# Index-phase transposes of inputs and queries split into 64-row halves over two PSUM banks, with the next layer's first input tiles evicted inside the output phase

A Trainium2 kernel in raw Bass, reviewed for correctness before it was run.

## The reference

~~~python
import numpy as np
import jax
import jax.numpy as jnp
from jax import lax
D_MODEL = 1024
BATCH = 1
SEQ = 2048
DEPTH = 2
DEC_BATCH = 8
DEC_SEQ = 8
PAST_LEN = 2048
PAGE_SIZE = 128
HEAD_DIM = 64
D_MIX = D_MODEL
H_SB = 6
H_DSA = 6
H_DSA_KV = 2
D_SB = H_SB * HEAD_DIM
D_DSA = H_DSA * HEAD_DIM
D_CONV = D_MIX - D_SB - D_DSA
D_DSA_KV = H_DSA_KV * HEAD_DIM
CONV_W = 3
N_IDX_HEADS = 8
IDX_DIM = 64
TOPK_MAX = 256
Q_BLOCK = 128
ROPE_THETA = 10000.0
LN_EPS = 1e-5
DN_ALPHA = (2 * DEPTH) ** 0.25
DN_BETA = (8 * DEPTH) ** -0.25
IN_SPLITS = (D_CONV, D_CONV, D_CONV, D_CONV,
             D_SB, D_SB, D_SB, D_SB,
             D_DSA, D_DSA_KV, D_DSA_KV, D_DSA,
             N_IDX_HEADS * IDX_DIM, IDX_DIM, N_IDX_HEADS)
D_IN = sum(IN_SPLITS)
kernel_name = 'hymba_conv_stickbreak_dsa_step'
def split_in(h):
    offs = np.cumsum(IN_SPLITS)[:-1].tolist()
    return jnp.split(h, offs, axis=-1)
def layer_norm(x, g, b):
    xf = x.astype(jnp.float32)
    mu = xf.mean(-1, keepdims=True)
    var = jnp.square(xf - mu).mean(-1, keepdims=True)
    y = (xf - mu) * lax.rsqrt(var + LN_EPS) * g.astype(jnp.float32) + b.astype(jnp.float32)
    return y.astype(x.dtype)
def rope(x, pos):
    half = x.shape[-1] // 2
    inv_freq = jnp.float32(ROPE_THETA) ** (-jnp.arange(half, dtype=jnp.float32) / half)
    ang = pos.astype(jnp.float32)[:, None] * inv_freq[None, :]
    cos = jnp.cos(ang)[:, None, :]
    sin = jnp.sin(ang)[:, None, :]
    xf = x.astype(jnp.float32)
    x1, x2 = xf[..., :half], xf[..., half:]
    return jnp.concatenate([x1 * cos - x2 * sin, x2 * cos + x1 * sin], axis=-1).astype(x.dtype)
def over_query_blocks(fn, q_arrays, q_pos):
    t = q_pos.shape[0]
    blk = Q_BLOCK if t % Q_BLOCK == 0 else t
    n = t // blk
    def split(a):
        return jnp.moveaxis(a.reshape(a.shape[0], n, blk, *a.shape[2:]), 1, 0)
    xs = tuple(split(a) for a in q_arrays) + (q_pos.reshape(n, blk),)
    out = lax.map(lambda a: fn(*a), xs)
    out = jnp.moveaxis(out, 0, 1)
    return out.reshape(out.shape[0], t, *out.shape[3:])
def stick_breaking(q, k, v, q_pos, k_pos):
    z = jnp.einsum('bqhd,bkhd->bhqk', q, k).astype(jnp.float32) * HEAD_DIM ** -0.5
    causal = (k_pos[None, :] < q_pos[:, None])[None, None]
    log_beta = jax.nn.log_sigmoid(z)
    log_keep = jnp.where(causal, jax.nn.log_sigmoid(-z), 0.0)
    after = lax.cumsum(log_keep, axis=3, reverse=True) - log_keep
    a = jnp.where(causal, jnp.exp(log_beta + after), 0.0)
    return jnp.einsum('bhqk,bkhd->bqhd', a.astype(v.dtype), v)
def dsa_attend(q, qi, wi, q_pos, k, v, ki, k_pos, topk):
    bq, tq = q.shape[0], q.shape[1]
    s = jnp.einsum('bqhe,bke->bqhk', qi, ki).astype(jnp.float32)
    score = jnp.einsum('bqhk,bqh->bqk', jax.nn.relu(s), wi.astype(jnp.float32))
    admissible = k_pos[None, :] <= q_pos[:, None]
    score = jnp.where(admissible[None], score, -jnp.inf)
    _, idx = lax.top_k(score, topk)
    take = jax.vmap(lambda rows, ids: rows[ids])
    kg = take(k, idx)
    vg = take(v, idx)
    valid = k_pos[idx] <= q_pos[None, :, None]
    qg = q.reshape(bq, tq, H_DSA_KV, H_DSA // H_DSA_KV, HEAD_DIM)
    logits = jnp.einsum('bqgrd,bqkgd->bqgrk', qg, kg).astype(jnp.float32) * HEAD_DIM ** -0.5
    logits = jnp.where(valid[:, :, None, None, :], logits, -jnp.inf)
    p = jax.nn.softmax(logits, axis=-1)
    o = jnp.einsum('bqgrk,bqkgd->bqgrd', p.astype(v.dtype), vg)
    return o.reshape(bq, tq, H_DSA, HEAD_DIM)
def trunk_layer(x, pos, past, conv_buf, w_in, conv_w, w_out, ln_g, ln_b):
    bn, t = x.shape[0], x.shape[1]
    h = jnp.einsum('btd,de->bte', x, w_in)
    (cb, cc, ch, cg, sq, sk, sv, sg, dq, dk, dv, dg, iq, ik, iw) = split_in(h)
    u = cc * ch
    u_full = jnp.concatenate([conv_buf.astype(u.dtype), u], axis=1)
    conv = conv_w[0] * u_full[:, 0:t]
    for i in range(1, CONV_W):
        conv = conv + conv_w[i] * u_full[:, i:i + t]
    y_a = cb * conv * jax.nn.silu(cg)
    new_conv = u_full[:, -(CONV_W - 1):]
    sb_new = jnp.stack([sk.reshape(bn, t, H_SB, HEAD_DIM),
                        sv.reshape(bn, t, H_SB, HEAD_DIM)], axis=2)
    dsa_new = jnp.stack([rope(dk.reshape(bn, t, H_DSA_KV, HEAD_DIM), pos),
                         dv.reshape(bn, t, H_DSA_KV, HEAD_DIM)], axis=2)
    ki_new = rope(ik[:, :, None, :], pos)[:, :, 0, :]
    if past is None:
        sb_all, dsa_all, ki_all, k_pos = sb_new, dsa_new, ki_new, pos
    else:
        p_sb, p_dsa, p_ki = past
        sb_all = jnp.concatenate([p_sb.astype(sb_new.dtype), sb_new], axis=1)
        dsa_all = jnp.concatenate([p_dsa.astype(dsa_new.dtype), dsa_new], axis=1)
        ki_all = jnp.concatenate([p_ki.astype(ki_new.dtype), ki_new], axis=1)
        k_pos = jnp.concatenate([jnp.arange(p_sb.shape[1], dtype=jnp.int32), pos])
    n_keys = sb_all.shape[1]
    q_sb = sq.reshape(bn, t, H_SB, HEAD_DIM)
    k_sb, v_sb = sb_all[:, :, 0], sb_all[:, :, 1]
    y_b = over_query_blocks(lambda qb, pb: stick_breaking(qb, k_sb, v_sb, pb, k_pos), (q_sb,), pos)
    y_b = y_b.reshape(bn, t, D_SB) * jax.nn.silu(sg)
    q_d = rope(dq.reshape(bn, t, H_DSA, HEAD_DIM), pos)
    qi = rope(iq.reshape(bn, t, N_IDX_HEADS, IDX_DIM), pos)
    wi = iw * (N_IDX_HEADS * IDX_DIM) ** -0.5
    k_d, v_d = dsa_all[:, :, 0], dsa_all[:, :, 1]
    topk = min(TOPK_MAX, n_keys // 4)
    y_c = over_query_blocks(
        lambda qb, qib, wib, pb: dsa_attend(qb, qib, wib, pb, k_d, v_d, ki_all, k_pos, topk),
        (q_d, qi, wi), pos)
    y_c = y_c.reshape(bn, t, D_DSA) * jax.nn.silu(dg)
    mix = jnp.concatenate([y_a, y_b, y_c], axis=-1)
    out = jnp.einsum('bte,ed->btd', mix, w_out)
    x_new = layer_norm(DN_ALPHA * x + out, ln_g, ln_b)
    return x_new, sb_new, dsa_new, ki_new, new_conv
def gather_pages(pool, page_table):
    g = pool[page_table]
    return g.reshape(g.shape[0], g.shape[1] * g.shape[2], *g.shape[3:])
def setup_inputs(seed: int = 0) -> dict:
    key = jax.random.key(seed)
    ks = jax.random.split(key, 12)
    n_pages = PAST_LEN // PAGE_SIZE
    n_used = DEC_BATCH * n_pages
    n_pool = n_used + n_used // 4
    f32 = jnp.float32
    x_prompt = jax.random.normal(ks[0], (BATCH, SEQ, D_MODEL), f32)
    x_sample = jax.random.normal(ks[1], (DEC_BATCH, DEC_SEQ, D_MODEL), f32)
    cache_sb_kv = jax.random.normal(ks[2], (DEPTH, n_pool, PAGE_SIZE, 2, H_SB, HEAD_DIM), f32)
    cache_dsa_kv = jax.random.normal(ks[3], (DEPTH, n_pool, PAGE_SIZE, 2, H_DSA_KV, HEAD_DIM), f32)
    cache_dsa_kidx = jax.random.normal(ks[4], (DEPTH, n_pool, PAGE_SIZE, IDX_DIM), f32)
    state_conv = jax.random.normal(ks[5], (DEPTH, DEC_BATCH, CONV_W - 1, D_CONV), f32)
    page_table = jax.random.permutation(ks[6], n_pool)[:n_used].reshape(DEC_BATCH, n_pages).astype(jnp.int32)
    w_in = jax.random.normal(ks[7], (DEPTH, D_MODEL, D_IN), f32) * D_MODEL ** -0.5
    conv_w = jax.random.normal(ks[8], (DEPTH, CONV_W, D_CONV), f32) * CONV_W ** -0.5
    w_out = jax.random.normal(ks[9], (DEPTH, D_MIX, D_MODEL), f32) * (D_MIX ** -0.5 * DN_BETA)
    ln_g = 1.0 + 0.02 * jax.random.normal(ks[10], (DEPTH, D_MODEL), f32)
    ln_b = 0.02 * jax.random.normal(ks[11], (DEPTH, D_MODEL), f32)
    return {'x_prompt': x_prompt, 'x_sample': x_sample,
            'cache_sb_kv': cache_sb_kv, 'cache_dsa_kv': cache_dsa_kv,
            'cache_dsa_kidx': cache_dsa_kidx, 'state_conv': state_conv,
            'page_table': page_table,
            'w_in': w_in, 'conv_w': conv_w, 'w_out': w_out, 'ln_g': ln_g, 'ln_b': ln_b}
def reference(x_prompt, x_sample, cache_sb_kv, cache_dsa_kv, cache_dsa_kidx, state_conv,
              page_table, w_in, conv_w, w_out, ln_g, ln_b):
    bp, tp = x_prompt.shape[0], x_prompt.shape[1]
    ts = x_sample.shape[1]
    past_len = page_table.shape[1] * PAGE_SIZE
    pos_p = jnp.arange(tp, dtype=jnp.int32)
    pos_s = past_len + jnp.arange(ts, dtype=jnp.int32)
    zero_buf = jnp.zeros((bp, CONV_W - 1, D_CONV), x_prompt.dtype)
    xp, xs = x_prompt, x_sample
    p_sb, p_dsa, p_ki, p_conv = [], [], [], []
    s_sb, s_dsa, s_ki, s_conv = [], [], [], []
    for l in range(DEPTH):
        xp, a, b, c, d = trunk_layer(xp, pos_p, None, zero_buf,
                                     w_in[l], conv_w[l], w_out[l], ln_g[l], ln_b[l])
        p_sb.append(a); p_dsa.append(b); p_ki.append(c); p_conv.append(d)
        past = (gather_pages(cache_sb_kv[l], page_table),
                gather_pages(cache_dsa_kv[l], page_table),
                gather_pages(cache_dsa_kidx[l], page_table))
        xs, a, b, c, d = trunk_layer(xs, pos_s, past, state_conv[l],
                                     w_in[l], conv_w[l], w_out[l], ln_g[l], ln_b[l])
        s_sb.append(a); s_dsa.append(b); s_ki.append(c); s_conv.append(d)
    return (xp, xs,
            jnp.stack(p_sb), jnp.stack(p_dsa), jnp.stack(p_ki), jnp.stack(p_conv),
            jnp.stack(s_sb), jnp.stack(s_dsa), jnp.stack(s_ki), jnp.stack(s_conv))
_drawn_inputs = setup_inputs
def setup_inputs(seed=0):
    import zlib
    import numpy as np
    out = dict(_drawn_inputs(seed))
    spreads = {}
    factors = {'cache_dsa_kv': 3.023, 'cache_dsa_kidx': 3.227}
    for name, (base, spread) in spreads.items():
        noise = np.random.default_rng([zlib.crc32(name.encode()), seed]).standard_normal(out[name].shape)
        drawn = base * np.exp(spread * noise) if base else spread * noise
        out[name] = jnp.asarray(drawn.astype(out[name].dtype))
    for name, factor in factors.items():
        out[name] = (out[name] * factor).astype(out[name].dtype)
    return out
~~~

## The kernel before

This version passed the check below.

Parts that the change does not touch are left out, as marked.

~~~python
from contextlib import ExitStack
import concourse.bass as bass
from concourse import mybir
ALU = mybir.AluOpType
ACT = mybir.ActivationFunctionType
F32 = mybir.dt.float32
I32 = mybir.dt.int32
AX_X = mybir.AxisListType.X
ds = bass.ds
P = 128
D = 1024
KC = D // P
DEPTH = 2
SEQ = 2048
NT = SEQ // P
NB, NQ = 8, 8
NS = NB * NQ
ROWS = SEQ + NS
N_POOL = 160
NPG = 16
HD = 64
HSB, HDSA, HKV, HIDX = 6, 6, 2, 8
TOPK = 256
EPS = 1e-5
ALPHA = (2 * DEPTH) ** 0.25
QSCALE = HD ** -0.5
WSCALE = (HIDX * HD) ** -0.5
CB, CC, CH, CG = 0, 256, 512, 768
SQ, SK, SV, SG = 1024, 1408, 1792, 2176
DQ, DK, DV, DG = 2560, 2944, 3072, 3200
IQ, IK, IW = 3584, 4096, 4160
DIN = 4168
NCH = -(-DIN // 512)
FREE = 512
OUT_OF_REACH = -3.0e38
LEAST = -2.9e38
EXP_LN_SET = 6
SILU_SET = 18
SIGMOID_SET = 2
NKEY = SEQ + NQ
SPG = NPG + 1
SC_OFF = [64 * t * (t + 1) for t in range(NT + 1)]
def build(nc, ins, outs):
# ... lines 44 to 46 left out
    XS = nc.dram_tensor("xs", (ROWS, D), F32).ap()
    HS = nc.dram_tensor("hs", (NS, DIN), F32).ap()
    US = nc.dram_tensor("us", (DEPTH, NB, 2 + NQ, 256), F32).ap()
    YS = nc.dram_tensor("ys", (NS, 768), F32).ap()
    QTD = nc.dram_tensor("stick_qT", (384, SEQ), F32).ap()
    KTD = nc.dram_tensor("stick_kT", (384, SEQ), F32).ap()
    SGD = nc.dram_tensor("stick_gateT", (384, SEQ), F32).ap()
    DQD = nc.dram_tensor("sparse_qT", (384, SEQ), F32).ap()
    DKD = nc.dram_tensor("sparse_kT", (P, SEQ), F32).ap()
    DGD = nc.dram_tensor("sparse_gateT", (384, SEQ), F32).ap()
    YTD = nc.dram_tensor("mixT", (D, SEQ), F32).ap()
    SBD = nc.dram_tensor("sample_bias", (NB * HDSA * NQ, NKEY), F32).ap()
# ... lines 59 to 67 left out
    with ctx:
        def raw_sem(name):
            return ctx.enter_context(nc.semaphore(name))
# ... lines 71 to 78 left out
        ident = ctx.enter_context(nc.sbuf_tensor("ident", [P, P], F32))
        octets = ctx.enter_context(nc.sbuf_tensor("octets", [P, P], F32))
        notcausal = ctx.enter_context(nc.sbuf_tensor("notcausal", [P, NQ], F32))
        hsel = ctx.enter_context(nc.sbuf_tensor("hsel", [P, 2 * NQ], F32))
        pages = ctx.enter_context(nc.sbuf_tensor("pages", [1, NB * NPG], I32))
        ARENA = 52560
        arena = ctx.enter_context(nc.sbuf_tensor("arena", [P, ARENA], F32))
        psum = ctx.enter_context(nc.psum_tensor("banks", [P, 8 * FREE], F32))
        bank = [psum[:, i * FREE:(i + 1) * FREE] for i in range(8)]
        X_FIRST_PAGES = arena[:, ARENA - NPG * P:ARENA].rearrange("p (j c) -> p j c", j=NPG)
# ... lines 89 to 98 left out
        NBAR = 7
# ... lines 100 to 122 left out
        def y_rows(l, t):
            if l < DEPTH - 1:
                return XS[t * P:t * P + rows_of(t), :]
            return y_prompt[0, t * P:(t + 1) * P, :] if t < NT else y_sample.rearrange("b t d -> (b t) d")
        def start_gpsimd(pool):
            nc.gpsimd.memset(ident[:], 0.0).then_inc(s_one, 1)
            pool.wait_ge(s_one, 1)
            nc.gpsimd.affine_select(out=ident[:], in_=ident[:], compare_op=ALU.not_equal, fill=1.0,
                                    base=0, pattern=[[-1, P]], channel_multiplier=1)
        def later_gpsimd(pool):
# ... lines 133 to 146 left out
        SCW, XTC = SC_OFF[NT], ROWS
        W_AT = SCW + NKEY + 1 + 130
# ... lines 149 to 155 left out
        thr, need, above = (sel_state[:, 17 * k:17 * k + 17] for k in range(1, 4))
        xn = [arena[:, SCW + D * v:SCW + D * v + D] for v in range(2)]
        xT = carve(KC * XTC).rearrange("p (c t) -> p c t", c=KC)
        cs = carve(17 * HD).rearrange("p (t d) -> p t d", t=17)
        W1 = carve(KC * 584).rearrange("p (c n) -> p c n", c=KC)
        ikT = carve(SEQ)
        iqT = [carve(FREE).rearrange("p (c q) -> p c q", c=4) for _ in range(2)]
        iqn = [carve(648) for _ in range(4)]
        ir = [carve(2 * FREE).rearrange("p (e k) -> p e k", e=2) for _ in range(2)]
# ... lines 165 to 167 left out
        s_x = sems("x_loaded", 2)
        s_ff, s_fe = sems("transposed_in_psum", 2), sems("transposed_in_sbuf", 2)
        s_a1f, s_a1e = sem("index_columns_in_psum"), sem("index_columns_in_sbuf")
        s_rp, s_dup = sem("index_rope_steps"), sem("index_key_twice")
# ... lines 172 to 176 left out
        IUNITS = [(t, c, h) for t in range(2, NT) for c in range(t // 4 + 1) for h in range(HIDX // 2)]
        NIU = len(IUNITS)
        IBEFORE = [sum(HIDX // 2 * (s // 4 + 1) for s in range(2, t)) for t in range(NT + 1)]
        WOVEN = 4
        def woven(s):
            return s <= NT and WOVEN <= s - 3
        FILLS = [("x", 0)]
        for s in range(NT + 2):
            fills = [("x", s + 1)] if s + 1 <= NT else []
            fills += [("b", s - 2)] if 2 <= s else []
            FILLS += fills[::-1] if woven(s) else fills
        NF = len(FILLS)
        XFILL = [FILLS.index(("x", t)) for t in range(NT + 1)]
        BFILL = [FILLS.index(("b", t)) for t in range(NT)]
        XUSE = (9, 8)
        HALFW = 292
        def weave_units(t):
            return HIDX // 2 * max(1, t // 4)
        KSTORES = [5, 4, 4, 4]
        KS_EXTRA = 2
# ... lines 197 to 199 left out
        def load_x_tile(sp, l, t):
            sp.dma_start(xn[t % 2][0:rows_of(t), :], x_rows(l, t)).then_inc(s_x[t % 2], 16)
        def load_index_weights(sp, l):
            src = w_in[l].rearrange("(c p) n -> p c n", p=P)
# ... lines 204 to 206 left out
        def next_x_tile(sp, l, t):
            sp.wait_ge(s_ff[1], at(s_ff[1], l * NF + XFILL[t - 2] + 1))
            if l:
                sp.wait_ge(s_ost[t % 2], at(s_ost[t % 2], 16 * ((l - 1) * OUSES[t % 2] + STORED_AT[t])))
# ... lines 211 to 234 left out
                sp.wait_ge(s_ks[r], at(s_ks[r], 16 * (l + 1) * (KSTORES[r] + (KS_EXTRA if r == NT % 4 else 0))))
            sample_index_queries(sp, l, 0)
            sp.wait_ge(s_a1f, at(s_a1f, 17 * (l + 1)))
            for e in range(2):
                sample_keys_load(sp, l, 1, e)
            sample_keys_load(sp, l, 2, 0)
        def index_tensor(pe, l):
            def take_x(t):
                f = l * NF + XFILL[t]
                pe.wait_ge(s_x[t % 2], at(s_x[t % 2], 16 * (l * XUSE[t % 2] + t // 2 + 1)))
                for j in range(2):
                    pe.wait_ge(s_fe[j], at(s_fe[j], f))
                    for c in range(4):
                        k = nc.tensor.transpose(bank[2 + j][:, c * P:c * P + rows_of(t)], xn[t % 2][0:rows_of(t), (4 * j + c) * P:(4 * j + c + 1) * P],
                                                ident[0:rows_of(t), 0:rows_of(t)])
                    k.then_inc(s_ff[j], 1)
            def columns(s, lo, hi):
                if lo == 0 and hi > 0:
                    for j in range(2):
                        pe.wait_ge(s_fe[j], at(s_fe[j], l * NF + XFILL[s] + 1))
                    pe.wait_ge(s_a1e, at(s_a1e, l * 17 + s))
                for x in range(lo, hi):
                    k, v = x // 2, x % 2
                    if s == 0 and x % 8 == 0:
                        pe.wait_ge(s_w1[k // 4], at(s_w1[k // 4], 16 * (l + 1)))
                    r = slice(v * NS, (v + 1) * NS) if s == NT else slice(0, P)
                    m = nc.tensor.matmul(bank[v][r, 0:HALFW], xT[:, k, s * P:s * P + rows_of(s)],
                                         W1[:, k, v * HALFW:(v + 1) * HALFW], start=(k == 0), stop=(k == KC - 1))
                    if x == 2 * KC - 1:
                        m.then_inc(s_a1f, 1)
            def take_queries(t):
                r = iqn[t % 4]
                f = l * NF + BFILL[t]
                pe.wait_ge(s_dup, at(s_dup, l * 17 + t + 1))
                pe.wait_ge(s_fe[0], at(s_fe[0], f))
                for c in range(4):
                    k = nc.tensor.transpose(bank[2][:, c * P:(c + 1) * P], r[:, c * P:(c + 1) * P], ident[:])
                k.then_inc(s_ff[0], 1)
                pe.wait_ge(s_fe[1], at(s_fe[1], f))
                nc.tensor.transpose(bank[3][:, 0:P], r[:, 512:640], ident[:]).then_inc(s_ff[1], 1)
            if l:
                vector_sum(pe, l - 1, (NLAST - 1, 12))
            take_x(0)
            i = 0
            for s in range(NT + 3):
                if l and s == 2:
                    meet(pe, l * NBAR)
                    vector_sum(pe, l - 1, (NLAST, 21))
                    evicted(pe, l - 1, (NLAST, "u3"))
                if s + 1 <= NT and not woven(s):
                    take_x(s + 1)
                if s <= NT and not woven(s):
                    columns(s, 0, 2 * KC)
                if 2 <= s <= NT + 1 and not woven(s):
                    take_queries(s - 2)
                if 2 <= s - 3 < NT:
                    t = s - 3
                    for j in range(2):
                        pe.wait_ge(s_fe[j], at(s_fe[j], l * NF + BFILL[t] + 1))
                    for c in range(t // 4 + 1):
                        w = width(t, c)
                        for h in range(HIDX // 2):
                            pe.wait_ge(s_ir, at(s_ir, l * NIU + i - 1))
                            for e in range(2):
                                a = e * HD
                                k = nc.tensor.matmul(bank[4 + 2 * (i % 2) + e][:, 0:w], iqT[t % 2][a:a + HD, h, :], ikT[a:a + HD, c * FREE:c * FREE + w],
                                                     start=True, stop=True)
                            k.then_inc(s_iz, 1)
                            i += 1
                            if woven(s):
                                u = HIDX // 2 * c + h
                                if u == 1:
                                    take_queries(s - 2)
                                if u == 4 and s + 1 <= NT:
                                    take_x(s + 1)
                                columns(s, *(min(2 * KC, 2 * KC * v // weave_units(t)) for v in (u, u + 1)))
        def index_scalar(act, l):
            def take_x(t):
                f = l * NF + XFILL[t]
                for j in range(2):
                    act.wait_ge(s_ff[j], at(s_ff[j], f + 1))
                    nc.scalar.copy(xT[:, 4 * j:4 * j + 4, t * P:t * P + rows_of(t)],
                                   bank[2 + j].rearrange("p (c t) -> p c t", c=4)[:, :, 0:rows_of(t)]).then_inc(s_fe[j], 1)
            def evict(s):
                r = iqn[s % 4]
                act.wait_ge(s_a1f, at(s_a1f, l * 17 + s + 1))
                if s >= 4:
                    d = s - 4
                    act.wait_ge(s_ks[s % 4], at(s_ks[s % 4], stored_rows(l, s)))
                    act.wait_ge(s_ff[1], at(s_ff[1], l * NF + BFILL[d] + 1))
                    act.wait_ge(s_ie, at(s_ie, 2 * (l * NIU + IBEFORE[d + 1])))
                n = rows_of(s)
                right = bank[1][NS:2 * NS, :] if s == NT else bank[1]
                nc.scalar.copy(r[0:n, 0:HALFW], bank[0][0:n, 0:HALFW])
                nc.scalar.copy(r[0:n, HALFW:576], right[:, 0:576 - HALFW])
                nc.scalar.mul(r[0:n, 640:648], right[:, 576 - HALFW:HALFW], WSCALE).then_inc(s_a1e, 1)
            def take_queries(t):
                f = l * NF + BFILL[t]
                act.wait_ge(s_ff[0], at(s_ff[0], f + 1))
                if t >= 2:
                    act.wait_ge(s_iz, at(s_iz, l * NIU + IBEFORE[t - 1]))
                nc.scalar.copy(iqT[t % 2], bank[2].rearrange("p (c q) -> p c q", c=4)).then_inc(s_fe[0], 1)
                act.wait_ge(s_ff[1], at(s_ff[1], f + 1))
                nc.scalar.copy(ikT[:, t * P:(t + 1) * P], bank[3][:, 0:P]).then_inc(s_fe[1], 1)
            if l:
                pool_sum(act, l - 1, "sample6")
            take_x(0)
            i = 0
            for s in range(NT + 3):
                if l and s == 2:
                    meet(act, l * NBAR)
                if s + 1 <= NT and not woven(s):
                    take_x(s + 1)
                if s <= NT and not woven(s):
                    evict(s)
                if 2 <= s <= NT + 1 and not woven(s):
                    take_queries(s - 2)
                if 2 <= s - 3 < NT:
                    t = s - 3
                    for c in range(t // 4 + 1):
                        w = width(t, c)
                        for h in range(HIDX // 2):
                            b = i % 2
                            z = psum[:, (4 + 2 * b) * FREE:(6 + 2 * b) * FREE].rearrange("p (e k) -> p e k", e=2)
                            act.wait_ge(s_iz, at(s_iz, l * NIU + i + 1))
                            act.wait_ge(s_ie, at(s_ie, 2 * (l * NIU + i - 1)))
                            nc.scalar.activation(ir[b][:, :, 0:w], z[:, :, 0:w], ACT.Relu).then_inc(s_ir, 1)
                            i += 1
                            if t >= NT - 2 and i % 2:
                                j = (i - IBEFORE[NT - 2]) // 2
                                sample_keys_load(act, l, 2, 1, j, j + 1)
                            u = HIDX // 2 * c + h
                            if woven(s) and u == 1:
                                take_queries(s - 2)
                            if woven(s) and u == 4 and s + 1 <= NT:
                                take_x(s + 1)
                            if woven(s) and u + 1 == weave_units(t):
                                evict(s)
        def index_vector(dve, l):
            if l == 0:
                later_vector(dve)
            else:
                rows_stored(dve, l)
            i = 0
            for t in range(2, NT):
                dve.wait_ge(s_a1e, at(s_a1e, l * 17 + t + 1))
                if t == NT - 1:
                    dve.wait_ge(s_rp, at(s_rp, 6 * (l * 17 + 17)))
# ... lines 383 to 405 left out
        def index_gpsimd(pool, l):
# ... lines 407 to 420 left out
            for t in range(NT + 1):
                n = l * 17 + t
                pool.wait_ge(s_a1e, at(s_a1e, n + 1))
                pool.wait_ge(s_rp, at(s_rp, 6 * n))
                r = rows_of(t)
                c9 = cs[0:r, t, 0:32].unsqueeze(1).broadcast_to([r, 9, 32])
                s9 = cs[0:r, t, 32:64].unsqueeze(1).broadcast_to([r, 9, 32])
# ... lines 428 to 435 left out
        sc, scs, sel_state = scores_region(carve)
        carve(KC * XTC + 17 * HD)
        xk = [X_FIRST_PAGES] + [carve(NPG * P).rearrange("p (j c) -> p j c", j=NPG) for _ in range(2)]
        xkT = carve(SPG * P)
        xqT = carve(NS)
        xr = [carve(FREE) for _ in range(2)]
        assert 2 * NPG * P + SPG * P + NS + 2 * FREE <= KC * 584 + SEQ + 2 * FREE
        xkn = [carve(P) for _ in range(3)]
        xq, xw = [sel_state[:, 0:P]] + [carve(P) for _ in range(2)], [sel_state[:, P:P + 1]] + [carve(1) for _ in range(2)]
        xsel = carve(2 * NQ)
        assert 2 * NPG * P + SPG * P + NS + 2 * FREE + 5 * P + 2 + 2 * NQ <= KC * FREE + 4 * FREE + FREE * 2 + 4 + 1030
        XB = (0, 1, 2, 0)
        s_xm0, s_xnew = sem("x_new_rows_zeroed"), sem("x_first_new_rows_loaded")
# ... lines 449 to 454 left out
        XCH = [(c * FREE, min(NKEY, c * FREE + FREE)) for c in range(-(-NKEY // FREE))]
        NX = len(XCH)
        XU = (3, 2)
        NPR = NB // 2
# ... lines 459 to 489 left out
        def sindex_tensor(pe, l):
# ... lines 491 to 516 left out
            for v in range(2):
                pe.wait_ge(s_fe[v], at(s_fe[v], NF * (l + 1)))
            for g in range(NPR):
                n = l * NPR + g
                pe.wait_ge(s_xq[g], at(s_xq[g], 64 * (l + 1)))
                pe.wait_ge(s_xqe, at(s_xqe, n))
                nc.tensor.transpose(bank[2][:, 0:NS], xq[g % 3][0:NS, :], ident[0:NS, 0:NS]).then_inc(s_xqf, 1)
                pe.wait_ge(s_xk[g], at(s_xk[g], 16 * (34 if g else 32) * (l + 1)))
                transposes(g, 0)
# ... lines 526 to 534 left out
        def sindex_scalar(act, l):
            def keys(g, j):
# ... lines 537 to 539 left out
                act.wait_ge(s_xz, at(s_xz, NX * n))
                nc.scalar.copy(xkT[:, j * FREE:j * FREE + w], bank[0][:, 0:w]).then_inc(s_xte2[0], 1)
            def relu(g, c):
                n, w = l * NPR + g, XCH[c][1] - XCH[c][0]
# ... lines 544 to 546 left out
            for g in range(NPR):
                n = l * NPR + g
                act.wait_ge(s_xqf, at(s_xqf, n + 1))
                act.wait_ge(s_xz, at(s_xz, NX * n))
                nc.scalar.copy(xqT, bank[2][:, 0:NS]).then_inc(s_xqe, 1)
                if g == 1:
                    for v in range(2):
# ... lines 554 to 600 left out
        NHB = 4
# ... lines 602 to 611 left out
        NPASS = 32
# ... lines 613 to 616 left out
        CHUNKS = ("sk", "c0", "c1", "dq", "dkv", "sv", "sq", "sg", "dg")
        WD = {"sk": 384, "c0": 512, "c1": 512, "dq": 384, "dkv": 256, "sv": 384, "sq": 384, "sg": 384, "dg": 384}
        COL = {"sk": SK, "dq": DQ, "dkv": DK, "sv": SV, "sq": SQ, "sg": SG, "dg": DG}
        PERM = ("dq", "dg")
        PUNITS = []
# ... lines 622 to 627 left out
        NPU = len(PUNITS)
        UFIRST = {name: [u[0] for u in PUNITS].index(name) for name in CHUNKS}
        NTB = {"sk": 3, "dq": 3, "dkv": 1}
        TRU = [i for i, (name, kind, t, _) in enumerate(PUNITS) if name in NTB and t < NT]
        NTR = len(TRU)
# ... lines 633 to 648 left out
        PSTEPS, PSTORED = [0], [[0] * NHB]
# ... lines 650 to 652 left out
        NPS = PSTEPS[-1]
# ... lines 654 to 662 left out
        SELTILES = list(range(2, NT + 1))
        NSEL = len(SELTILES)
        NBIT = 31
        NSTAT = 3 + 4 * NSEL
        TLAG = 2
        def rows_of(t):
            return NS if t == NT else P
        def scores(t):
# ... lines 671 to 795 left out
        def project_scalar(act, l):
            def evict_samples(i):
# ... lines 798 to 812 left out
                else:
                    nc.scalar.copy(lo, left)
                    nc.scalar.copy(hi, right).then_inc(s_pe, 1)
            for i in range(NPU + TLAG):
                if i < NPU:
# ... lines 818 to 837 left out
                    else:
                        nc.scalar.copy(h[0:r, 0:w], b[0:r, 0:w]).then_inc(s_pe, 1)
                if i - TLAG in TRU:
                    n = TRU.index(i - TLAG)
                    w = NTB[PUNITS[i - TLAG][0]] * P
                    act.wait_ge(s_tp, at(s_tp, l * NTR + n + 1))
                    act.wait_ge(s_ts[n % 2], at(s_ts[n % 2], 16 * (l * (NTR // 2) + n // 2)))
                    nc.scalar.copy(tb[n % 2][:, 0:w], bank[4 + n % 2][:, 0:w]).then_inc(s_te2, 1)
        def project_gpsimd(pool, l):
            pool.wait_ge(s_cw, at(s_cw, 32 * (l + 1)))
# ... lines 848 to 892 left out
        NCOUNT = NPASS * NSEL
        NSTEP = 4 + 2 * NBIT
        s_sum = sem("comparisons_summed")
        PASS = [NT, NT - 2, NT - 1] + [t for t in SELTILES if t < NT - 2]
        PCOLS = [0]
        for name, kind, t, j in PUNITS:
            PCOLS.append(PCOLS[-1] + (FREE if kind == "F" else WD[name] if t < NT else WD[name] // 2))
        SUM_SLOTS = [40 * k + 19 for k in range(NPASS)]
# ... lines 901 to 969 left out
        NPAIR = HSB // 2
        SUNITS = [(p, t, c) for p in range(NPAIR) for t in range(NT) for c in range(t // 4, -1, -1)]
        NSU = len(SUNITS)
        SPAIR = NSU // NPAIR
        SLAST = {16 * p + t: SUNITS.index((p, t, 0)) for p in range(NPAIR) for t in range(NT)}
# ... lines 975 to 982 left out
        GL = 4
# ... lines 984 to 993 left out
        DIAGS = [0]
        for i in range(NSU):
            DIAGS.append(DIAGS[-1] + diagonal(i))
        PUSES = (2, 1)
# ... lines 998 to 1011 left out
        VLOADS = (2, 4, 4)
# ... lines 1013 to 1056 left out
        def stick_tensor(pe, l):
# ... lines 1058 to 1070 left out
            def transposes(m):
# ... lines 1072 to 1075 left out
                if m % SPAIR == 0:
                    if p == 0:
                        pe.wait_ge(s_bva, at(s_bva, 64 * (l + 1)))
                    else:
                        pe.wait_ge(s_bvl[u], at(s_bvl[u], values_loaded(l, p)))
                    nc.tensor.transpose(bank[4][:, 0:NT], bVl[u], ident[0:NT, 0:NT]).then_inc(s_blt, 1)
                    pe.wait_ge(s_blc, at(s_blc, 3 * l + p + 1))
                pe.wait_ge(s_bs1, at(s_bs1, 2 * (L0 + m + 1)))
# ... lines 1084 to 1117 left out
        def stick_scalar(act, l):
# ... lines 1119 to 1127 left out
            def copies(m):
                if m % SPAIR == 0:
                    p = m // SPAIR
                    act.wait_ge(s_blt, at(s_blt, 3 * l + p + 1))
                    if p == 2:
                        act.wait_ge(s_by, at(s_by, l * 48 + NT))
                    nc.scalar.copy(bVlT[p % 2], bank[4][:, 0:NT]).then_inc(s_blc, 1)
                w = chunk_width(m)
                act.wait_ge(s_bt, at(s_bt, L0 + m + 1))
                act.wait_ge(s_bv, at(s_bv, L0 + m - 2))
                nc.scalar.copy(by_query(stayT[m % 3], w), halves_in_psum(w)).then_inc(s_bc, 1)
            for j in range(NSU // 2 + 2):
                for n in (2 * j - 1, 2 * j):
# ... lines 1141 to 1145 left out
        BPIECES = [(SC_OFF[t] + a, min(SC_OFF[t] + a + FREE, SC_OFF[t + 1])) for t in SELTILES[0:NSEL - 1] for a in range(0, (t + 1) * P, FREE)]
        BAFTER = [n for n in range(NSU) if n >= 24 and diagonal(n) and SUNITS[n][1] >= 4][0:len(BPIECES) * 2]
# ... lines 1148 to 1233 left out
        DJOBS = [(t, c) for t in range(NT) for c in range(3)]
        NDJ = len(DJOBS)
        DUNITS = [(e, k) for e, (t, c) in enumerate(DJOBS) for k in range(t // 4 + 1)]
        NDU = len(DUNITS)
        DFIRST = [DUNITS.index((e, 0)) for e in range(NDJ)] + [NDU]
# ... lines 1239 to 1245 left out
        DL = 3
        JDVE = NDJ - 3
        JLATE = 41
# ... lines 1249 to 1253 left out
        DSTEPS = []
# ... lines 1255 to 1257 left out
        DORDER = []
# ... lines 1259 to 1271 left out
        DGATES = [[] for _ in range(NDJ + 1)]
# ... lines 1273 to 1366 left out
        def sparse_scalar(act, l):
# ... lines 1368 to 1373 left out
            for e in range(NDJ + DL):
                f = e - DL
                late = f >= 0 and e < NDJ and DFIRST[f + 1] - DFIRST[f] > 1
                if f >= 0:
                    for x in range(DFIRST[f + 1] - DFIRST[f]):
# ... lines 1379 to 1381 left out
                        act.wait_ge(s_dav, at(s_dav, U0 + i - 2))
                        nc.scalar.copy(by_query(weightsT(i), w), halves_in_psum(w)).then_inc(s_dc, 1)
                        if late and x == 0:
                            exps(e - 1, 1)
# ... lines 1386 to 1442 left out
        ACH, APC, NAU = 5, 4, 5 * NB
        SROWS, DROWS, CW4 = 80, HDSA * NQ, APC * P
        NAV = NAU + ACH
# ... lines 1446 to 1454 left out
        A_DK = W_AT + 2 * SEQ + 6 * FREE
# ... lines 1456 to 1463 left out
        A_NEW = ARENA - 1024
# ... lines 1465 to 1471 left out
        NASB, NADA = len(asb), len(ada)
        QROWS = (32, 32, 16)
# ... lines 1474 to 1686 left out
        def sattn_scalar(act, l):
            U0, V0, C0 = l * NAU, l * NAV, 4 * NB * l
            sparse_rows_stored(act, l)
            act.wait_ge(s_aqf, at(s_aqf, 2 * l + 1))
            nc.scalar.copy(aqT[:, 0:6, :], bank[0][:, 0:6 * SROWS].rearrange("p (b r) -> p b r", b=6)).then_inc(s_aqe, 1)
            nc.scalar.copy(aqT[:, 6:8, :], bank[1][:, 0:2 * SROWS].rearrange("p (b r) -> p b r", b=2)).then_inc(s_aqe, 1)
            for s in range(1, NAU + 2):
                n = s - 1
# ... lines 1695 to 1699 left out
                if s < NAU and s % ACH:
                    q = chunk(s)
                    act.wait_ge(s_akf[0], at(s_akf[0], C0 + q + 1))
                    act.wait_ge(s_azs, at(s_azs, U0 + s))
                    nc.scalar.copy(by_token(akT[:, 0:2 * CW4]), halves(psum[:, 0:2 * FREE])).then_inc(s_ake[0], 1)
                if s + 2 < NAU and (s + 2) % ACH and chunk(s + 2) >= 4:
                    q = chunk(s + 2)
# ... lines 1707 to 1718 left out
        def sattn_vector(dve, l):
# ... lines 1720 to 1724 left out
            for s in range(1, NAV + 4):
# ... lines 1726 to 1757 left out
                if s < NAU and s % ACH:
                    q = chunk(s)
                    dve.wait_ge(s_akf[1], at(s_akf[1], C0 + q + 1))
                    dve.wait_ge(s_azd, at(s_azd, U0 + s))
                    nc.vector.tensor_copy(by_token(akT[:, 2 * CW4:4 * CW4]), halves(psum[:, 2 * FREE:4 * FREE])).then_inc(s_ake[1], 1)
                m = s - 3
                if 0 <= m < NAV:
# ... lines 1765 to 1819 left out
        NLN = 11
        NTP, STP = NT // 2, NT // 2 - 2
        NLAST = NTP - 1
# ... lines 1823 to 1832 left out
        OPRODUCTS, OPRODUCTS_LAST = (1, 6, 5, 2, 7, 4, 3), (1, 6, 5, 2, 3, 7, 4)
        MM_AT = numbered(per_pair(OPRODUCTS, OPRODUCTS_LAST, {STP: ["sample"]}))
        EV_AT = numbered(per_pair(("p1", "u2", "u3"), ("p1", "u2", "u3"), {}))
        SUM_AT = numbered(["T2", "T3", "T4"] + per_pair((22, 11, 21, 12), (22, 11, 12, 21), {STP: ["sample0", "sample1"]}))
        GATE_AFTER = {2: (0, 1, 2), 3: (3, 4), 4: (5, 6)}
        POOL_AT = numbered(["T1", (0, "S1"), (0, "S2"), (0, "S3"), (0, "S4")] + [
# ... lines 1839 to 1842 left out
        NMM, NEV, NSUM, NPOOL = (len(t) for t in (MM_AT, EV_AT, SUM_AT, POOL_AT))
        LN_ORDER = []
        for j in range(NTP):
            LN_ORDER += ([NT] if j == STP else []) + ([2 * j, 2 * j + 1] if j == NLAST else [2 * j + 1, 2 * j])
        LN_AT = {t: k for k, t in enumerate(LN_ORDER)}
        OUSES = (9, 8)
        STORED_AT = {t: [x for x in LN_ORDER if x % 2 == t % 2].index(t) + 1 for t in LN_ORDER}
# ... lines 1850 to 1853 left out
        def vector_sum(eng, l, name):
            eng.wait_ge(s_osum, at(s_osum, l * NSUM + SUM_AT[name]))
        def pool_sum(eng, l, name):
            eng.wait_ge(s_opl, at(s_opl, l * NPOOL + POOL_AT[name]))
        def load_mix(sp, l, j):
# ... lines 1859 to 1888 left out
        def output_sync(sp, l):
# ... lines 1890 to 1901 left out
            for k, t in enumerate(LN_ORDER):
# ... lines 1903 to 1917 left out
                sp.wait_ge(s_oln, at(s_oln, NLN * (l * 17 + k + 1)))
                sp.dma_start(y_rows(l, t), oo[t % 2][0:rows_of(t), :]).then_inc(s_ost[t % 2], 16)
                if t + 4 < NT:
                    load_residual(sp, l, t + 4)
            if l == DEPTH - 1:
                rows_stored(sp, DEPTH)
                sp.wait_ge(s_init, 16 * (2 + DEPTH))
        def weight_sums_gpsimd(pool, l):
            pool.wait_ge(s_ow[0], at(s_ow[0], 48 * (l + 1)))
# ... lines 1927 to 1940 left out
        def gate_sample(pool, l, j):
# ... lines 1942 to 1954 left out
            if j == 4:
                pool_sum(pool, l, "sample4")
                nc.gpsimd.tensor_tensor(ocv[r, 0:256], ocv[r, 0:256], ocv[r, 512:768], ALU.add).then_inc(s_opl, 1)
                pool_sum(pool, l, "sample5")
                nc.gpsimd.tensor_tensor(mix[r, 0:256], ocv[r, 0:256], obg[r], ALU.mult).then_inc(s_opl, 1)
        def output_gpsimd(pool, l):
# ... lines 1961 to 1964 left out
            def fourth_row_sum(j):
                if j:
                    product_done(pool, l, (j - 1, 3))
                pool_sum(pool, l, (j, "S2"))
                nc.gpsimd.tensor_tensor(oS4, A12(j), row_sums_at(j)[1], ALU.subtract).then_inc(s_opl, 1)
            def joined(j, name, out):
                evicted(pool, l, (j, name))
                nc.gpsimd.tensor_tensor(out, out, op1, ALU.add).then_inc(s_opl, 1)
            def finished(j, q, part):
                t, c = 2 * j + q // 10 - 1, q % 10 - 1
                vector_sum(pool, l, (j, q))
                pool_sum(pool, l, (j, part))
                o = orr[t % 4][:, c * FREE:(c + 1) * FREE]
                nc.gpsimd.tensor_tensor(o, o, ou2 if part == "u2" else ou3, ALU.add).then_inc(s_opl, 1)
# ... lines 1979 to 1996 left out
        def output_tensor(pe, l):
# ... lines 1998 to 2002 left out
            def sample_transposes():
                pool_sum(pe, l, "sample6")
                vector_sum(pe, l, (STP - 2, 21))
                for c in range(KC):
                    k = nc.tensor.transpose(bank[3][:, c * NS:(c + 1) * NS], mix[0:NS, c * P:(c + 1) * P], ident[0:NS, 0:NS])
                k.then_inc(s_otf, 1)
            def sample():
                pe.wait_ge(s_ote, at(s_ote, l + 1))
                for k in range(KC):
                    for c in range(2):
                        m = nc.tensor.matmul(bank[3][c * NS:(c + 1) * NS, :], omS[:, k, :], wo[:, k, c * FREE:(c + 1) * FREE],
                                             start=(k == 0), stop=(k == KC - 1), skip_group_check=True)
                m.then_inc(s_omm, 1)
            def row_times_weights(j):
# ... lines 2017 to 2022 left out
            def sums_6(j):
                pool_sum(pe, l, (j, "S2"))
                vector_sum(pe, l, "T2")
                if j >= 2:
# ... lines 2027 to 2035 left out
            def onto_6(j):
                evicted(pe, l, (j, "u2"))
                pool_sum(pe, l, (j, "S3"))
                vector_sum(pe, l, "T3")
                product(j, 7, 4 * (j % 2) + 1, oS3, oT3, first=False)
            def row_times_sums(j):
                if j == STP:
                    vector_sum(pe, l, "sample1")
                if j >= 2:
# ... lines 2045 to 2047 left out
            def onto_5(j):
                vector_sum(pe, l, (j, 22))
                pool_sum(pe, l, (j, "S4"))
                product(j, 3, 4 * (j % 2) + 2, oS4, B22, first=False)
            for j in range(NTP):
# ... lines 2053 to 2056 left out
                if j < NLAST:
                    onto_6(j)
                    row_times_sums(j)
                    if j == STP - 1:
                        sample_transposes()
                    onto_5(j)
                    if j == STP - 1:
                        sample()
                else:
                    onto_5(j)
                    onto_6(j)
                    row_times_sums(j)
        def output_scalar(act, l):
            def rsqrt(t):
                T = l * 17 + LN_AT[t]
                act.wait_ge(s_oln, at(s_oln, NLN * T + 4))
                nc.scalar.activation(ors, ove, ACT.Ln).then_inc(s_oact, 1)
                act.wait_ge(s_oact, at(s_oact, 2 * T + 1))
                nc.scalar.activation(ors, ors, ACT.Exp, scale=-0.5).then_inc(s_oact, 1)
            for j in range(NTP):
                b = 4 * (j % 2)
                if j:
                    rsqrt(2 * j - 1)
                product_done(act, l, (j, 1))
                if j:
                    pool_sum(act, l, (j - 1, "u3"))
                nc.scalar.copy(op1, bank[b]).then_inc(s_oev, 1)
                product_done(act, l, (j, 6))
                if j:
                    pool_sum(act, l, (j - 1, 12))
                nc.scalar.copy(ou2, bank[b + 1]).then_inc(s_oev, 1)
                if j:
                    rsqrt(2 * j - 2)
                if j == STP:
                    rsqrt(NT)
                product_done(act, l, (j, 7))
                if j:
                    pool_sum(act, l, (j - 1, 21))
                nc.scalar.copy(ou3, bank[b + 1]).then_inc(s_oev, 1)
                if j == STP - 1:
                    act.wait_ge(s_otf, at(s_otf, l + 1))
                    nc.scalar.copy(omS, bank[3].rearrange("p (c t) -> p c t", c=KC)).then_inc(s_ote, 1)
            rsqrt(NT - 2)
            rsqrt(NT - 1)
        def output_vector(dve, l):
            def part(j, q, p, b):
                t, c = 2 * j + q // 10 - 1, q % 10 - 1
                dve.wait_ge(s_ox[t % 4], at(s_ox[t % 4], 16 * (l * (NT // 4) + t // 4 + 1)))
                product_done(dve, l, (j, p))
                o = orr[t % 4][:, c * FREE:(c + 1) * FREE]
                nc.vector.scalar_tensor_tensor(o, o, ALPHA, bank[4 * (j % 2) + b], ALU.mult, ALU.add).then_inc(s_osum, 1)
            def sample_sums():
                product_done(dve, l, "sample")
                dve.wait_ge(s_ol, at(s_ol, 144 * (l + 1)))
                for c in range(2):
                    o = orr_s[0:NS, c * FREE:(c + 1) * FREE]
                    nc.vector.scalar_tensor_tensor(o, o, ALPHA, bank[3][c * NS:(c + 1) * NS, :], ALU.mult, ALU.add).then_inc(s_osum, 1)
            def norm(t):
                T = l * 17 + LN_AT[t]
                u, r = t % 2, slice(0, rows_of(t))
                x, j = (orr[t % 4] if t < NT else orr_s), t // 2
                if t == NT:
                    vector_sum(dve, l, "sample1")
                elif u:
                    pool_sum(dve, l, (j, 22))
                    pool_sum(dve, l, (j, 21))
                else:
                    vector_sum(dve, l, (j, 11))
                    pool_sum(dve, l, (j, 12))
                for c in range(2):
                    nc.vector.bn_stats(ost[r, c * 6:(c + 1) * 6], x[r, c * FREE:(c + 1) * FREE]).then_inc(s_oln, 1)
# ... lines 2128 to 2148 left out
            dve.wait_ge(s_ow[0], at(s_ow[0], 48 * (l + 1)))
            pool_sum(dve, l, "T1")
            nc.vector.tensor_tensor(oT2, B22, oT1, ALU.subtract).then_inc(s_osum, 1)
            nc.vector.tensor_tensor(oT3, B22, B12, ALU.subtract).then_inc(s_osum, 1)
            vector_sum(dve, l, "T2")
            nc.vector.tensor_tensor(oT4, B21, oT2, ALU.subtract).then_inc(s_osum, 1)
            for j in range(NTP):
                if j == STP:
                    sample_sums()
                    norm(NT)
# ... lines 2159 to 2178 left out
        def _(sp):
            start_sync(sp)
            for l in range(DEPTH):
                barrier(sp, l * NBAR)
                index_sync(sp, l)
# ... lines 2184 to 2196 left out
        def _(pe):
            set_credits(pe, 0)
            for l in range(DEPTH):
                if l:
                    arrive(pe)
# ... lines 2202 to 2217 left out
        def _(act):
            load_functions(act, SILU_SET)
            set_credits(act, 1)
            for l in range(DEPTH):
                if l:
                    arrive(act)
# ... lines 2224 to 2281 left out
INS = ["x_prompt", "x_sample", "cache_sb_kv", "cache_dsa_kv", "cache_dsa_kidx", "state_conv",
       "page_table", "w_in", "conv_w", "w_out", "ln_g", "ln_b"]
OUTS = [(1, SEQ, D), (NB, NQ, D),
# ... lines 2285 to 2293 left out
def kernel(**inputs):
# ... lines 2295 to 2299 left out
    for name in INS + ["rope_cs"]:
        a = rope_table() if name == "rope_cs" else np.ascontiguousarray(inputs[name])
        arrays[f"in_{name}"] = a
        ins.append(nc.dram_tensor(f"in_{name}", a.shape, mybir.dt.from_np(a.dtype), kind="ExternalInput").ap())
    for i, shape in enumerate(OUTS):
        outs.append(nc.dram_tensor(f"out_{i}", shape, F32, kind="ExternalOutput").ap())
# ... lines 2306 to 2309 left out
~~~

## The change

The PE transposes of input tiles and index queries use 64-row halves, so that the two halves occupy different row groups of the array and can run side by side. Token half `e` goes to bank `2 + e`, and ScalarE rejoins the halves through `token_halves` while evicting up to four chunks per signal. In the output phase, ScalarE now evicts input tiles 0 and 1 of the next layer before the last `rsqrt`, so PE can begin the next layer during the final layer norm. One `rsqrt` in pair `STP` is also moved earlier.

~~~diff
--- before.py
+++ after.py
@@ -243,12 +243,14 @@
                 f = l * NF + XFILL[t]
                 pe.wait_ge(s_x[t % 2], at(s_x[t % 2], 16 * (l * XUSE[t % 2] + t // 2 + 1)))
                 for j in range(2):
                     pe.wait_ge(s_fe[j], at(s_fe[j], f))
-                    for c in range(4):
-                        k = nc.tensor.transpose(bank[2 + j][:, c * P:c * P + rows_of(t)], xn[t % 2][0:rows_of(t), (4 * j + c) * P:(4 * j + c + 1) * P],
-                                                ident[0:rows_of(t), 0:rows_of(t)])
-                    k.then_inc(s_ff[j], 1)
+                for c in range(KC):
+                    for e in range(rows_of(t) // HD):
+                        r = slice(e * HD, (e + 1) * HD)
+                        k = nc.tensor.transpose(bank[2 + e][:, c * HD:(c + 1) * HD], xn[t % 2][r, c * P:(c + 1) * P], ident[r, r])
+                    if c % 4 == 3:
+                        k.then_inc(s_ff[c // 4], 1)
             def columns(s, lo, hi):
                 if lo == 0 and hi > 0:
                     for j in range(2):
                         pe.wait_ge(s_fe[j], at(s_fe[j], l * NF + XFILL[s] + 1))
@@ -265,14 +267,16 @@
             def take_queries(t):
                 r = iqn[t % 4]
                 f = l * NF + BFILL[t]
                 pe.wait_ge(s_dup, at(s_dup, l * 17 + t + 1))
-                pe.wait_ge(s_fe[0], at(s_fe[0], f))
-                for c in range(4):
-                    k = nc.tensor.transpose(bank[2][:, c * P:(c + 1) * P], r[:, c * P:(c + 1) * P], ident[:])
-                k.then_inc(s_ff[0], 1)
-                pe.wait_ge(s_fe[1], at(s_fe[1], f))
-                nc.tensor.transpose(bank[3][:, 0:P], r[:, 512:640], ident[:]).then_inc(s_ff[1], 1)
+                for j in range(2):
+                    pe.wait_ge(s_fe[j], at(s_fe[j], f))
+                for c in range(5):
+                    for e in range(2):
+                        q = slice(e * HD, (e + 1) * HD)
+                        k = nc.tensor.transpose(bank[2 + e][:, c * HD:(c + 1) * HD], r[q, c * P:(c + 1) * P], ident[q, q])
+                    if c >= 3:
+                        k.then_inc(s_ff[c - 3], 1)
             if l:
                 vector_sum(pe, l - 1, (NLAST - 1, 12))
             take_x(0)
             i = 0
@@ -307,15 +311,18 @@
                                     take_queries(s - 2)
                                 if u == 4 and s + 1 <= NT:
                                     take_x(s + 1)
                                 columns(s, *(min(2 * KC, 2 * KC * v // weave_units(t)) for v in (u, u + 1)))
+        def token_halves(c0, c1):
+            return psum[:, 2 * FREE:4 * FREE].rearrange("p (e c q) -> p e c q", e=2, q=HD)[:, :, c0:c1, :]
+        def take_x_scalar(act, l, t):
+            f = l * NF + XFILL[t]
+            for j in range(2):
+                act.wait_ge(s_ff[j], at(s_ff[j], f + 1))
+                n = rows_of(t) // HD
+                nc.scalar.copy(xT[:, 4 * j:4 * j + 4, t * P:t * P + rows_of(t)].rearrange("p c (e q) -> p e c q", e=n),
+                               token_halves(4 * j, 4 * j + 4)[:, 0:n, :, :]).then_inc(s_fe[j], 1)
         def index_scalar(act, l):
-            def take_x(t):
-                f = l * NF + XFILL[t]
-                for j in range(2):
-                    act.wait_ge(s_ff[j], at(s_ff[j], f + 1))
-                    nc.scalar.copy(xT[:, 4 * j:4 * j + 4, t * P:t * P + rows_of(t)],
-                                   bank[2 + j].rearrange("p (c t) -> p c t", c=4)[:, :, 0:rows_of(t)]).then_inc(s_fe[j], 1)
             def evict(s):
                 r = iqn[s % 4]
                 act.wait_ge(s_a1f, at(s_a1f, l * 17 + s + 1))
                 if s >= 4:
@@ -332,20 +339,19 @@
                 f = l * NF + BFILL[t]
                 act.wait_ge(s_ff[0], at(s_ff[0], f + 1))
                 if t >= 2:
                     act.wait_ge(s_iz, at(s_iz, l * NIU + IBEFORE[t - 1]))
-                nc.scalar.copy(iqT[t % 2], bank[2].rearrange("p (c q) -> p c q", c=4)).then_inc(s_fe[0], 1)
+                nc.scalar.copy(iqT[t % 2].rearrange("p c (e q) -> p e c q", e=2), token_halves(0, 4)).then_inc(s_fe[0], 1)
                 act.wait_ge(s_ff[1], at(s_ff[1], f + 1))
-                nc.scalar.copy(ikT[:, t * P:(t + 1) * P], bank[3][:, 0:P]).then_inc(s_fe[1], 1)
-            if l:
-                pool_sum(act, l - 1, "sample6")
-            take_x(0)
+                nc.scalar.copy(ikT[:, t * P:(t + 1) * P].rearrange("p (e q) -> p e q", e=2), token_halves(4, 5)[:, :, 0, :]).then_inc(s_fe[1], 1)
+            if l == 0:
+                take_x_scalar(act, l, 0)
             i = 0
             for s in range(NT + 3):
                 if l and s == 2:
                     meet(act, l * NBAR)
-                if s + 1 <= NT and not woven(s):
-                    take_x(s + 1)
+                if s + 1 <= NT and not woven(s) and (l == 0 or s > 0):
+                    take_x_scalar(act, l, s + 1)
                 if s <= NT and not woven(s):
                     evict(s)
                 if 2 <= s <= NT + 1 and not woven(s):
                     take_queries(s - 2)
@@ -366,9 +372,9 @@
                             u = HIDX // 2 * c + h
                             if woven(s) and u == 1:
                                 take_queries(s - 2)
                             if woven(s) and u == 4 and s + 1 <= NT:
-                                take_x(s + 1)
+                                take_x_scalar(act, l, s + 1)
                             if woven(s) and u + 1 == weave_units(t):
                                 evict(s)
         def index_vector(dve, l):
             if l == 0:
@@ -2076,17 +2082,19 @@
             for j in range(NTP):
                 b = 4 * (j % 2)
                 if j:
                     rsqrt(2 * j - 1)
+                if j == STP:
+                    rsqrt(2 * j - 2)
                 product_done(act, l, (j, 1))
                 if j:
                     pool_sum(act, l, (j - 1, "u3"))
                 nc.scalar.copy(op1, bank[b]).then_inc(s_oev, 1)
                 product_done(act, l, (j, 6))
                 if j:
                     pool_sum(act, l, (j - 1, 12))
                 nc.scalar.copy(ou2, bank[b + 1]).then_inc(s_oev, 1)
-                if j:
+                if j and j != STP:
                     rsqrt(2 * j - 2)
                 if j == STP:
                     rsqrt(NT)
                 product_done(act, l, (j, 7))
@@ -2096,8 +2104,12 @@
                 if j == STP - 1:
                     act.wait_ge(s_otf, at(s_otf, l + 1))
                     nc.scalar.copy(omS, bank[3].rearrange("p (c t) -> p c t", c=KC)).then_inc(s_ote, 1)
             rsqrt(NT - 2)
+            if l + 1 < DEPTH:
+                pool_sum(act, l, "sample6")
+                for t in range(2):
+                    take_x_scalar(act, l + 1, t)
             rsqrt(NT - 1)
         def output_vector(dve, l):
             def part(j, q, p, b):
                 t, c = 2 * j + q // 10 - 1, q % 10 - 1
~~~

## The check

The check is the build for the chip, then a run in the instruction-level simulator with its race detector on. The run must end, and the outputs must be finite and agree with the reference within bounds. The ways it can end:

A. it passes
B. a data race: two accesses to the same memory (SBUF, PSUM or DRAM) that nothing orders, a PSUM bank conflict among them
C. a semaphore race: a wait that different increments can meet, or an increment or clear that is not ordered with a wait and can change what the wait sees
D. deadlock or hang: instructions wait on each other for ever, whether the build finds the cycle, the simulator stops, or the run times out
E. NaN or inf turns up in an output or on the way
F. wrong values: finite, but they differ from the reference by more than the check allows
G. a read of memory that was never written or still holds another tile's data, or an access out of bounds
H. the build refuses the kernel: no space, an operand or instruction that the hardware rules do not allow, or a check of the builder such as low-precision accumulation
I. the chip stops the program with an error

## The review, before the run

**Banks 2 and 3 within one fill: the riskiest place.** Before, group `j` was written to `bank[2 + j]` and signalled on `s_ff[j]`. ScalarE read bank 2 while PE wrote bank 3, so the two engines never shared a bank.

Now every chunk writes both banks: `bank[2 + e][:, c * HD:(c + 1) * HD]`. `s_ff[0]` rises after c = 3, when columns 0–255 of both banks are ready. PE then continues with c = 4..7 into columns 256–511 of the same banks, with no wait in between. That is eight more transposes.

ScalarE passes `act.wait_ge(s_ff[0], f + 1)` and reads `token_halves(0, 4)`, which is columns 0–255 of banks 2 and 3 on all partitions. The bytes are disjoint, but bank and quadrants are the same. The Trainium skill's PSUM page says a TensorE write and a ScalarE read in one bank × quadrant collide even at disjoint columns.

The fill's only PE waits on ScalarE, on `s_fe[j]` at `f`, stand at the head of the fill and cover the previous fill. Nothing orders chunks 4–7 against the first copy.

The overlap is also real in time. At layer 0, tile 0, ScalarE is already waiting for the signal, while PE has eight fp32 transposes left.

`take_queries` has the same shape. `s_ff[0]` rises at c = 3, then c = 4 writes columns 256–319 of both banks while ScalarE copies `token_halves(0, 4)`. Both signals after the last chunk, or separate bank pairs per signal as in `sattn` (banks 0–1 for `s_akf[0]`, 2–3 for `s_akf[1]`), would avoid it.

**Two row groups on PE.** e = 0 and e = 1 write different banks. The existing index matmuls use the same pattern with `bank[4 + 2 * (i % 2) + e]`. Safe.

**Counts.** Each fill still gives one increment to each `s_ff` and each `s_fe`. Layer 1 skips tiles 0 and 1 in `index_scalar` (`l == 0 or s > 0`) because the output phase evicted them. The order x0, x1, x2 is kept. Safe.

**Reuse of `xn` and `iqn`.** `next_x_tile` and `evict` wait for `s_ff[1]`, which now follows the last transpose of the fill. Safe.

**Shapes.**
- `ident[r, r]` shares partitions with its 64-row operand.
- Eight chunks × 64 columns fill exactly 512.
- `p (e c q)` gives strides 512, 64, 1, and the destination splits 128 tokens as (e q).
- The sample tile has n = 1 and uses bank 2 only.
- For queries, c = 4 is the doubled key, read by `token_halves(4, 5)`.

No unwritten column is read.

**Early eviction and deadlock.** ScalarE now waits for layer 1's x0 and x1 transposes before `rsqrt(NT - 1)`. PE needs the two x loads for that. If SP issued them after its barrier or after the last store, there would be a cycle. The loading lines are not shown. However, PE's own `vector_sum(pe, l - 1, (NLAST - 1, 12))` before `take_x(0)`, and its meeting only at s = 2, suggest loads inside the output phase. Likely safe.

**Early eviction and memory.** Writes to `xT` no longer follow norm 15's first steps on VectorE. PE's in-order completion still covers every matmul operand. Whether VectorE or GpSimd temporaries lie under tokens 0–255 of `xT` cannot be seen. Banks 2 and 3 are free after sum (6, 12), since pair 7 uses banks 4 and up.

**Moved `rsqrt`.** At j = 6 the order remains 11, 10, 16, matching `LN_ORDER`. Norm 10 depends on pair 5, which ScalarE has already evicted, and on nothing that ScalarE evicts of pair 6. Safe.

**Numerics.** These are the same fp32 transposes and copies, so there is no change.

Least trust: `if c % 4 == 3: k.then_inc(s_ff[c // 4], 1)` in `take_x`, together with `if c >= 3` in `take_queries`.

A 0.24, B 0.63, C 0.01, D 0.07, E 0.01, F 0.01, G 0.01, H 0.01, I 0.01

Forecast: B

## The result

The version failed with a data race.

~~~text
PsumBankConflict: PSUM bank conflict (core 0): Activation READ(banks) and the earlier PE WRITE(banks) both use PSUM bank 2, partitions 0-31, and nothing orders them: the earlier instruction is PE instruction #15 and engine Activation is only synchronized with PE instructions through #8. Two engines may not access one 2048-byte PSUM bank within the same 32-partition quadrant at the same time, reads included and whether or not their bytes overlap (here partitions 0-127 on PE and 0-127 on Activation): the bank is one single-ported RAM per partition and the hardware does not arbitrate. On trn2 the NEFF runs to completion and NRT reports TRAINIUM_NC_ERROR_TYPE_PSUM_COLLISION (NRT_EXEC_COMPLETED_WITH_ERR, code 1004), a colliding read can return corrupted data and a colliding Activation or DVE write is mostly dropped; measured for every pairing of a PE write, an Activation read or write and a DVE read or write in one block, clean across quadrants and across banks. Order the two with a semaphore wait, or put them on different banks. (neuron-cc's scheduler fences such pairs, in a pass concourse does not run; Tile serializes the accesses to each PSUM bank.)
Prior Instruction I-9413 :  PE Matmult out=[dt.float32@banks_set+1472:[[4096, 128], [1, 64]]] in=[dt.float32@ident_set:[[128, 64], [1, 64]], dt.float32@arena_set+18304:[[52560, 64], [1, 128]]] start_tensor_calc=True stop_tensor_calc=True is_transpose=True tile_size=(64, 128) tile_position=(0, 0) 
Current Instruction I-34289 : ACT TensorCopy wait:S[transposed_in_psum0]>=2 out=[dt.float32@arena_set+19595:[[52560, 128], [64, 2], [2112, 4], [1, 64]]] in=[dt.float32@banks_set+1024:[[4096, 128], [512, 2], [1, 256]]]  update:S[transposed_in_sbuf0]++1
~~~

## The repair

A later version passed the same check. Against the failing version:

~~~diff
--- before.py
+++ after.py
@@ -312,18 +312,19 @@
                                 if u == 4 and s + 1 <= NT:
                                     take_x(s + 1)
                                 columns(s, *(min(2 * KC, 2 * KC * v // weave_units(t)) for v in (u, u + 1)))
         def token_halves(c0, c1):
             return psum[:, 2 * FREE:4 * FREE].rearrange("p (e c q) -> p e c q", e=2, q=HD)[:, :, c0:c1, :]
         def take_x_scalar(act, l, t):
             f = l * NF + XFILL[t]
             for j in range(2):
                 act.wait_ge(s_ff[j], at(s_ff[j], f + 1))
+            for j in range(2):
                 n = rows_of(t) // HD
                 nc.scalar.copy(xT[:, 4 * j:4 * j + 4, t * P:t * P + rows_of(t)].rearrange("p c (e q) -> p e c q", e=n),
                                token_halves(4 * j, 4 * j + 4)[:, 0:n, :, :]).then_inc(s_fe[j], 1)
         def index_scalar(act, l):
             def evict(s):
                 r = iqn[s % 4]
                 act.wait_ge(s_a1f, at(s_a1f, l * 17 + s + 1))
                 if s >= 4:
                     d = s - 4
@@ -331,23 +332,23 @@
                     act.wait_ge(s_ff[1], at(s_ff[1], l * NF + BFILL[d] + 1))
                     act.wait_ge(s_ie, at(s_ie, 2 * (l * NIU + IBEFORE[d + 1])))
                 n = rows_of(s)
                 right = bank[1][NS:2 * NS, :] if s == NT else bank[1]
                 nc.scalar.copy(r[0:n, 0:HALFW], bank[0][0:n, 0:HALFW])
                 nc.scalar.copy(r[0:n, HALFW:576], right[:, 0:576 - HALFW])
                 nc.scalar.mul(r[0:n, 640:648], right[:, 576 - HALFW:HALFW], WSCALE).then_inc(s_a1e, 1)
             def take_queries(t):
                 f = l * NF + BFILL[t]
-                act.wait_ge(s_ff[0], at(s_ff[0], f + 1))
+                for j in range(2):
+                    act.wait_ge(s_ff[j], at(s_ff[j], f + 1))
                 if t >= 2:
                     act.wait_ge(s_iz, at(s_iz, l * NIU + IBEFORE[t - 1]))
                 nc.scalar.copy(iqT[t % 2].rearrange("p c (e q) -> p e c q", e=2), token_halves(0, 4)).then_inc(s_fe[0], 1)
-                act.wait_ge(s_ff[1], at(s_ff[1], f + 1))
                 nc.scalar.copy(ikT[:, t * P:(t + 1) * P].rearrange("p (e q) -> p e q", e=2), token_halves(4, 5)[:, :, 0, :]).then_inc(s_fe[1], 1)
             if l == 0:
                 take_x_scalar(act, l, 0)
             i = 0
             for s in range(NT + 3):
                 if l and s == 2:
                     meet(act, l * NBAR)
                 if s + 1 <= NT and not woven(s) and (l == 0 or s > 0):
                     take_x_scalar(act, l, s + 1)
~~~

## Which parts matter

Each of these was run through the same check:

- only the part of the repair at lines 321 to 321 (from `n = rows_of(t) // HD`) of the failing version: failed with a data race, as before
- only the part of the repair at lines 340 to 340 (from `act.wait_ge(s_ff[0], at(s_ff[0], f + 1))`) of the failing version: failed with a data race, as before
- only the part of the repair at lines 344 to 344 (from `act.wait_ge(s_ff[1], at(s_ff[1], f + 1))`) of the failing version: failed with a data race, as before
- the repair without its part at lines 321 to 321 (from `n = rows_of(t) // HD`) of the failing version: failed with a data race, as before
- the repair without its part at lines 340 to 340 (from `act.wait_ge(s_ff[0], at(s_ff[0], f + 1))`) of the failing version: failed with a data race, as before
- the repair without its part at lines 344 to 344 (from `act.wait_ge(s_ff[1], at(s_ff[1], f + 1))`) of the failing version: passed the check

## Why

**The fault.** Before the change, group `j` of a fill went into `bank[2 + j]` alone, and `s_ff[j]` announced that bank. ScalarE could empty bank 2 while PE filled bank 3.

The change makes the bank depend on the token half: `bank[2 + e][:, c * HD:(c + 1) * HD]`. Every chunk of a full tile now writes both banks. The signals still rise in two steps: `if c % 4 == 3:` then `k.then_inc(s_ff[c // 4], 1)`. `s_ff[0]` therefore says that columns 0–255 of both banks are ready, while columns 256–511 of the same banks are still to be written.

In `take_x_scalar` the loop waits for `s_ff[0]` and at once copies `token_halves(0, 4)`, then waits for `s_ff[1]`. PE has no wait between c = 3 and c = 4, because its `s_fe` waits stand at the head of the fill.

**The message.**
- PE output offset 1472 is 1024 + 448: bank 2, column 7 × 64, so c = 7 and e = 0.
- PE input offset 18304 is 17408 + 7 × 128, which is `xn[0]`, chunk 7.
- ScalarE reads from 1024, two runs of 256 columns 512 apart. That is `token_halves(0, 4)`.
- ScalarE writes from 19595, which equals `W_AT` (17408 + 2056 + 1 + 130). With strides 2112 and 64 this fits the start of `xT`: tile 0, j = 0.

A full tile makes two transposes per chunk. Counted from 1, c = 7 with e = 0 is the 15th, and c = 3 with e = 1, which carries the `s_ff[0]` increment, is the 8th. This fits "PE instruction #15" and "through #8", so the first fill of layer 0 is the one caught. The bytes do not overlap; the bank and quadrants do.

`take_queries` repeats the fault. `s_ff[0]` rises at c = 3, then c = 4 writes columns 256–319 of both banks while ScalarE may be reading columns 0–255.

**The repair.** The added `for j in range(2):` in `take_x_scalar` (line 321) makes both waits precede both copies. The part at line 340 does the same in `take_queries`. `s_ff[1]` follows the last transpose of a fill, so all PE writes of the fill are complete before ScalarE reads. PE's next fill waits for both `s_fe`, so the other direction is ordered too. This is a true ordering and cures the fault. Its price is that ScalarE no longer empties the first group while PE fills the second.

The runs of parts decide which lines matter. The part at line 321 alone fails, and so does the part at line 340 alone, so both places were faulty and both edits are needed. The repair without line 321 fails too, and so does the repair without line 340. Without line 344 the repair passes: the deleted wait for `s_ff[1]` had become redundant.

The repaired version keeps the half-row transposes, the moved `rsqrt` and the eviction of the next layer's tiles 0 and 1 inside `output_scalar`. None of these had to be given up: the fault lay in letting ScalarE read both banks on the first signal while PE was still writing them.

**Not settled.** The printed wait is `>=2`, where `f + 1` is 1 for the first fill. An offset of one added by `at` would explain it, but nothing confirms that. Nor does the message show that the two accesses overlapped in time, only that nothing ordered them. Raising both signals after the last chunk should serve as well; that is not run.

## On a chip

Yes, whenever the copy and a later transpose are in the same bank at the same time: the Trainium skill's PSUM page reports that a TensorE write and a ScalarE read in one bank × quadrant raise `PSUM_COLLISION` (status 1004) even at disjoint columns, and that the colliding read mostly gets wrong data. The tool message names the same error and says that such a read can return corrupted data; whether the two would overlap in a given run of this kernel is not shown.

## The review in hindsight

The review named the cause and chose the right letter. The deciding step was to ask which bank each signal now covers, rather than whether the bytes are disjoint: "The bytes are disjoint, but bank and quadrants are the same." It then looked for a PE wait between c = 3 and c = 4 and found only those at the head of the fill. It placed the overlap at layer 0, tile 0, which fits the message, and found the second site in `take_queries`. The runs of parts confirm that this site fails on its own.

One claim went further than its support: "The overlap is also real in time" rests on ScalarE already waiting at that point, which no line quoted there proves. The check did not need it, since a missing order is enough.

The 0.07 for deadlock in the early eviction was open at the time. The repaired version keeps that eviction and passes.

## What to carry to other kernels

When a change alters which PSUM bank a group of transposes writes, list again for each semaphore the banks that are finished when it rises. Before a reader on another engine starts on a signal given partway through a fill, check that the producer leaves those bank × quadrants alone until the reader is done; disjoint columns do not help. Look for the same pattern in every sibling routine that shares the banks: here the repair made both `take_x_scalar` and `take_queries` wait for the last signal, and repairing only one still failed.
